# A change to a kernel

A Trainium2 kernel in raw Bass. Each change is traced through the code before it is run; then its result is given, and at the end why.

## The inputs

From the reference program:

~~~python
D_MODEL = 1024
BATCH = 1
SEQ = 1024
DEPTH = 1
CHUNK = 64
EPS = 1e-6
D_MIX = D_MODEL
SB_HEADS = 8
SB_HEAD_DIM = 64
SB_WIDTH = SB_HEADS * SB_HEAD_DIM
SB_QBLOCK = 128
GDN_HEADS = 4
GDN_HEAD_DIM = 128
GDN_WIDTH = GDN_HEADS * GDN_HEAD_DIM
CONV_WIDTH = 4
SB_QKV_COLS = 3 * SB_WIDTH
GDN_QKV_COLS = 3 * GDN_WIDTH
GDN_GATE_COLS = GDN_WIDTH
IN_COLS = SB_QKV_COLS + GDN_QKV_COLS + GDN_GATE_COLS + 2 * GDN_HEADS
PEER_HEADS = 8
N_KEYS = 128
N_EXPERTS = N_KEYS * N_KEYS
PEER_TOPK = 16
PEER_QDIM = 256
PEER_HALF = PEER_QDIM // 2
PEER_TOKEN_BLOCK = 128
kernel_name = "hybrid_sbattn_gdn_peer_layer"
_drawn_inputs = setup_inputs
def setup_inputs(seed: int = 0) -> dict:
    key = jax.random.key(seed)
    ks = jax.random.split(key, 18)
    f32 = jnp.float32
    nrm = lambda k, shape, sc: jax.random.normal(k, shape, f32) * sc
    dt = jnp.exp(jax.random.uniform(ks[8], (DEPTH, GDN_HEADS), f32, np.log(1e-3), np.log(1e-1)))
    return {
        "x": jax.random.normal(ks[0], (BATCH, SEQ, D_MODEL), f32),
        "norm1_w": 1.0 + nrm(ks[1], (DEPTH, D_MODEL), 0.02),
        "w_in": nrm(ks[2], (DEPTH, D_MODEL, IN_COLS), D_MODEL ** -0.5),
        "sb_q_norm_w": 1.0 + nrm(ks[3], (DEPTH, SB_HEAD_DIM), 0.02),
        "sb_k_norm_w": 1.0 + nrm(ks[4], (DEPTH, SB_HEAD_DIM), 0.02),
        "sb_out_norm_w": 1.0 + nrm(ks[5], (DEPTH, SB_WIDTH), 0.02),
        "gdn_conv_w": nrm(ks[6], (DEPTH, CONV_WIDTH, GDN_QKV_COLS), CONV_WIDTH ** -0.5),
        "gdn_a_log": jnp.log(jax.random.uniform(ks[7], (DEPTH, GDN_HEADS), f32, 1.0, 16.0)),
        "gdn_dt_bias": dt + jnp.log(-jnp.expm1(-dt)),
        "gdn_out_norm_w": 1.0 + nrm(ks[9], (DEPTH, GDN_HEAD_DIM), 0.02),
        "w_out": nrm(ks[10], (DEPTH, D_MIX, D_MODEL), D_MIX ** -0.5),
        "norm2_w": 1.0 + nrm(ks[11], (DEPTH, D_MODEL), 0.02),
        "peer_w_q": nrm(ks[12], (DEPTH, D_MODEL, PEER_HEADS * PEER_QDIM), D_MODEL ** -0.5),
        "peer_sub_keys_1": nrm(ks[13], (DEPTH, PEER_HEADS, N_KEYS, PEER_HALF), PEER_HALF ** -0.5),
        "peer_sub_keys_2": nrm(ks[14], (DEPTH, PEER_HEADS, N_KEYS, PEER_HALF), PEER_HALF ** -0.5),
        "peer_u": nrm(ks[15], (DEPTH, N_EXPERTS, D_MODEL), D_MODEL ** -0.5),
        "peer_v": nrm(ks[16], (DEPTH, N_EXPERTS, D_MODEL), PEER_TOPK ** -0.5),
    }
def setup_inputs(seed=0):
    import zlib
    import numpy as np
    out = dict(_drawn_inputs(seed))
    spreads = {}
    factors = {'sb_q_norm_w': 5.4,
     'sb_k_norm_w': 6.286,
     'sb_out_norm_w': 10.346,
     'gdn_out_norm_w': 15.937,
     'norm2_w': 13.164}
    for name, (base, spread) in spreads.items():
        noise = np.random.default_rng([zlib.crc32(name.encode()), seed]).standard_normal(out[name].shape)
        drawn = base * np.exp(spread * noise) if base else spread * noise
        out[name] = __import__('jax').numpy.asarray(drawn.astype(out[name].dtype))
    for name, factor in factors.items():
        out[name] = (out[name] * factor).astype(out[name].dtype)
    return out
~~~

## The kernel

This version passes the check below. Parts that the changes do not touch are left out, as marked.

~~~python
import math
from contextlib import ExitStack
import concourse.bass as bass
from concourse import mybir
F32 = mybir.dt.float32
BF16 = mybir.dt.bfloat16
U32 = mybir.dt.uint32
ALU = mybir.AluOpType
ACT = mybir.ActivationFunctionType
AX = mybir.AxisListType
P = 128
S, D = 1024, 1024
NB = S // P
# ... lines 14 to 17 left out
SBW, GW = SBH * SBD, GH * GD
COL_SV = 2 * SBW
COL_G = 3 * SBW
COL_GATE = COL_G + 3 * GW
# ... lines 22 to 27 stand in the diff
BIG = 3e38
GELU_C = 0.044715
GELU_S = math.sqrt(2.0 / math.pi)
SEG = 2
ST = SEG * P
NSEG = NB // SEG
PAIR_COLS = {"g": COL_G, "v": COL_G + 8 * P, "s": 0, "a": COL_SV, "z": COL_GATE}
PAIRS = [("g", 0), ("s", 0), ("v", 0), ("g", 1), ("s", 1), ("a", 0), ("g", 2), ("s", 2), ("v", 1), ("g", 3), ("s", 3),
         ("a", 1), ("z", 0), ("z", 1)]
NP = len(PAIRS)
CH = [(kind, 2 * c + j) for kind, c in PAIRS for j in range(2)]
NCH = len(CH)
PW = 2
PW_FIRST = 4
RU, RV, RC = 5, 4, 6
def number(kinds, n):
    return sum(CH[m][0] in kinds for m in range(n + 1))
# ... lines 45 to 50 left out
def needs_tokens(n):
    return CH[n][0] == "v" or (CH[n][0] == "g" and CH[n][1] >= GH)
def stored(n):
    return CH[n][0] != "v"
def token_count(n):
    return sum(needs_tokens(m) for m in range(n + 1))
def stores_before(n, slot):
    return sum(stored(m) for m in range(slot, n, 4))
NORMS, CONVS, SILUS, TOKS = norm_count(NCH - 1), conv_count(NCH - 1), silu_count(NCH - 1), token_count(NCH - 1)
def v_slot(m):
    tail = m - SLOTS * (NB - 1)
    return m % RV if tail < 0 else tail % (RU + RV)
def v_filled(m):
    tail = m - SLOTS * (NB - 1)
# ... lines 65 to 67 left out
    return tail // (RU + RV) + 1 + (SLOTS * (NB - 1) // RV if slot < RV else 0)
def u_filled(k):
    return len(range(k, SLOTS * NB, RU))
def steps_before(b):
    return b * (b + 1) // 2
def loads_before(b, slot):
    return sum(len(range(slot, m + 1, 2)) for m in range(b))
def segment_before(b):
# ... lines 76 to 125 stand in the diff
    x_blk = x[0].rearrange("(n p) d -> n p d", p=P)
    out_blk = out[0].rearrange("(n p) d -> n p d", p=P)
    u_rows, v_rows = peer_u[0], peer_v[0]
    def scratch(name, shape):
        return nc.dram_tensor(name, shape, F32, kind="Internal").ap()
    d_w = scratch("d_w", (NP, P, KC * 256))
    d_qT = scratch("d_qT", (NB, P, 4, P))
    d_kT = scratch("d_kT", (NB, P, 4, P))
    d_v = scratch("d_v", (NB, P, SBW))
    d_gqT = scratch("d_gqT", (NB, P, GH, P))
    d_gkT = scratch("d_gkT", (NB, P, GH, P))
    d_gk = scratch("d_gk", (NB, P, GH, P))
    d_gv = scratch("d_gv", (NB, P, GH, P))
    d_gate = scratch("d_gate", (NB, P, GW))
    d_ab = scratch("d_ab", (NB, P, 2 * GH))
    d_subT = scratch("d_subT", (P, 2 * PH, NK))
    d_h = scratch("d_h", (NB, P, D))
    ctx = ExitStack()
    with ctx:
        def sb(name, shape, dt=F32):
            return ctx.enter_context(nc.sbuf_tensor(name, shape, dt))
        def sem(name):
            return ctx.enter_context(nc.semaphore(name))
# ... lines 149 to 157 left out
        iota16 = sb("iota16", [P, TOPK])
# ... lines 159 to 175 left out
        gates = [sb(f"gates{p}", [P, SLOTS]) for p in range(2)]
# ... lines 177 to 182 left out
        zz = ctx.enter_context(nc.psum_tensor("zz", [P, 2 * HALF], F32))
        rr = ctx.enter_context(nc.psum_tensor("rr", [P, 2 * HALF], F32))
        ox = ctx.enter_context(nc.psum_tensor("ox", [P, 2 * HALF], F32))
        va = ctx.enter_context(nc.psum_tensor("va", [P, 2 * HALF], F32))
        def bank(t, n):
            return t[:, n * HALF:(n + 1) * HALF]
        def heads(ap, h):
            return ap.rearrange("p (h c) -> p h c", h=h)
# ... lines 191 to 221 left out
        def T(n, m=1):
            return work[:, n * 512:(n + m) * 512]
        gqT, gkT, gk, gv, gate = (T(n) for n in range(5))
        subT = heads(T(0, 4), 2 * PH)
        qT, kT_t, v_t = T(5), [T(6), T(22)], [T(7), T(23)]
        x_in = T(5, 2)
        W = 8
        t_xt, t_p = T(W), T(W + 1)
        t_x = [t_xt, T(21)]
        t_dt, t_at, t_qd, t_vb, t_kbg, t_kd = (T(W + n) for n in range(2, 8))
        t_T, t_TT, t_u, t_wT, t_vn = (T(W + n) for n in range(8, 13))
        att_l, att_sp, att_u = [T(W), T(W + 3)], [T(W + 1), T(W + 4)], [T(W + 2), T(W + 5)]
        sq_att, sq_gdn = T(W + 6), T(W + 7)
        mixT = T(W, 2)
        h_sb = T(W + 2, 2)
        sq_h = T(W + 4, 2)
        hnT = T(W + 6, 2)
# ... lines 239 to 246 stand in the diff
        top_i = small[:, 256:512].bitcast(U32).rearrange("p (h c k) -> p h c k", h=PH, c=2)
        top_f = small[:, 512:768].rearrange("p (h c k) -> p h c k", h=PH, c=2)
# ... lines 249 to 255 stand in the diff
        e2 = small[:, 1408:1536].rearrange("p (h k) -> p h k", h=PH)
        g_sel = sm[:, 0:8]
        ex_in = sm[:, 8:24]
        ex = sm[:, 24:40]
# ... lines 260 to 263 left out
        gsum = sm[:, 160:168]
# ... lines 265 to 278 left out
        turned, turned_copied = sem("turned"), sem("turned_copied")
# ... lines 280 to 285 left out
        g_split, g_summed, ex_ready, ex_done = sem("g_split"), sem("g_summed"), sem("ex_ready"), sem("ex_done")
# ... lines 287 to 312 left out
        h_done, h_stored, h_squared, h_meaned, h_seeded = (sem("h_done"), sem("h_stored"), sem("h_squared"),
                                                           sem("h_meaned"), sem("h_seeded"))
        hn_done, hn_turned, hnT_act, hnT_dve = sem("hn_done"), sem("hn_turned"), sem("hnT_act"), sem("hnT_dve")
        pq_done, pq_copied, sub_in_b = sem("pq_done"), sem("pq_copied"), sem("sub_in_b")
        sc_done, sc_copied = sem("sc_done"), sem("sc_copied")
        best_shifted, best_exp = sem("best_shifted"), sem("best_exp")
# ... lines 319 to 339 left out
        def slot_of(g, j):
            if g == 0:
                return j % PW_FIRST, j // PW_FIRST
            first = len(range(j % PW, NP, PW_FIRST))
# ... lines 344 to 347 left out
        def _(sp):
# ... lines 349 to 370 left out
            def projection(g):
                b0 = SEG * g
                ahead = PW_FIRST if g == 0 else PW
                for n in range(NCH + 7):
                    m = n - 7
                    if m >= 0 and needs_tokens(m):
                        t = token_count(m) - 1
                        dst = d_gv if CH[m][0] == "v" else d_gk
                        sp.wait_ge(turned_copied, TOKS * g + t + 1)
# ... lines 380 to 387 left out
                    if 0 <= m < NCH and stored(m):
                        kind, c = CH[m]
# ... lines 390 to 394 left out
                        else:
                            dst = d_v if kind == "a" else d_gate
# ... lines 397 to 401 left out
            def projection_stored(g):
                for n in range(4):
                    sp.wait_ge(o_stored[n], 16 * stores_before(NCH, n) * (g + 1))
                for n in range(2):
                    sp.wait_ge(tok_stored[n], 16 * (TOKS // 2) * (g + 1))
                sp.wait_ge(ab_stored, 16 * SEG * (g + 1))
            def key_loads(b, j):
                t = steps_before(b) + j
                if j >= 2:
                    sp.wait_ge(z_done[0], t - 1)
# ... lines 412 to 417 stand in the diff
                    sp.wait_ge(pv_done[1], t - 1)
                sp.dma_start(v_t[j % 2], d_v[b - j]).then_inc(vj_landed[j % 2], 16)
            def mix_loads(b):
                if b:
                    sp.wait_ge(mix_done, b)
                    sp.wait_ge(sc_done, 4 * b)
                for dst, src in ((ab_in[:, :], d_ab), (gkT, d_gkT), (gqT, d_gqT), (gk, d_gk), (gv, d_gv)):
                    s2 = src[b] if len(src.shape) == 3 else src[b].rearrange("p h c -> p (h c)")
# ... lines 426 to 431 left out
            def mix_tail(b):
# ... lines 433 to 435 left out
                sp.dma_start(norm2b, norm2_w[0:1, :].to_broadcast([P, D])).then_inc(n2_landed, 16)
# ... lines 437 to 440 left out
                sp.dma_start(T(0, 4), d_subT.rearrange("p h k -> p (h k)")).then_inc(sub_in_b, 16)
                sp.wait_ge(h_done, b + 1)
                sp.dma_start(d_h[b], h_sb).then_inc(h_stored, 16)
# ... lines 444 to 452 left out
            for n, keys in enumerate((peer_sub_keys_1, peer_sub_keys_2)):
                sp.dma_start(heads(sub_in[n], PH), keys[0].rearrange("h k d -> k h d")).then_inc(sub_landed, 16)
# ... lines 455 to 460 left out
            for n in range(2):
                sp.wait_ge(sub_copied, n + 1)
                sp.dma_start(d_subT.rearrange("p (h c) k -> p h c k", c=2)[:, :, n, :],
                             heads(sub_out[n], PH)).then_inc(sub_stored, 16)
# ... lines 465 to 485 left out
            sp.wait_ge(y_stored, 64 * NB)
        @block.gpsimd
        def _(pool):
# ... lines 489 to 538 left out
            def gather_v(n):
                b, s = divmod(n, SLOTS)
                if s == 0:
                    pool.wait_ge(idxT_ready, b + 1)
                slot, times = v_slot(n), v_filled(n)
                if slot >= RV and times == 1:
                    pool.wait_ge(dotted, SLOTS * NB)
                elif b == NB - 1 and s >= RU + RV:
                    pool.wait_ge(v_used, n - RU - RV + 1)
                elif n >= RV:
                    pool.wait_ge(v_used, n - RV + 1)
                t = 32 * (s % 4) + s // 4
                g.indirect_dma_start(v_row(n), None, v_rows,
                                     bass.IndirectOffsetOnAxis(idxT[b % 3][:, t:t + 1], 0)).then_inc(
                                         v_landed[slot] if slot < RV else u_landed[slot - RV], 16)
# ... lines 554 to 564 stand in the diff
            act.preload_act_table_set("natural_log_exp_and_others")
            columns, here = [0], [-1]
            def point(*name):
                here[0] += 1
                i = here[0]
                assert POINTS[i] == name, (POINTS[i], name)
                if i in GELU:
                    act.wait_ge(gelu_arg, GELU[i] + 1)
                    a.activation(gelu_t[:, :], gelu_t[:, :], ACT.Exp, scale=-2.0 * GELU_S).then_inc(gelu_exp, 1)
                if i in TURN:
                    act.wait_ge(w_turned, TURN[i] + 1)
# ... lines 576 to 582 stand in the diff
                    h_reload(DONE[i - 3] + 1)
            def quarter_rows(rows, q):
                return rows.rearrange("(k j) (q c) -> q j k c", k=4, q=4)[q]
            def by_quarter(buf, q):
                return buf[32 * q:32 * q + 32, :].rearrange("j (k c) -> j k c", k=4)
            def h_reload(n):
                if n:
                    act.wait_ge(y_stored, 64 * n)
                act.wait_ge(h_stored, 16 * (n + 1))
# ... lines 592 to 597 left out
            def columns_to(n):
                while columns[0] < n:
                    m = columns[0]
                    columns[0] += 1
                    b, s = divmod(m, SLOTS)
                    if s == 0:
                        act.wait_ge(w_copied, b + 1)
                    if m >= RC:
                        act.wait_ge(v_used, m - RC + 1)
                    k, g = s % 4, s // 4
                    a.activation(column[:, m % RC, :], onehot[:, 31 - g:63 - g], ACT.Copy,
                                 scale=wT[b % 2][:, 32 * k + g:32 * k + g + 1]).then_inc(column_done, 1)
# ... lines 610 to 613 left out
            def projection(g):
# ... lines 615 to 620 left out
                a.activation(y8[:, 0:1], ss8[:, 0:1], ACT.Copy).then_inc(x_squared, 1)
# ... lines 622 to 634 left out
                for n in range(NCH + 9):
                    if n < NCH:
                        act.wait_ge(projected, NCH * g + n + 1)
                        if CH[n][0] in "saz":
                            if n >= 7:
                                act.wait_ge(normed, NCH * g + n - 6)
                            a.activation(s_ring[n % 7], mm_bank[n % 2], ACT.Copy).then_inc(evacuated, 1)
                        else:
# ... lines 643 to 645 left out
                            a.activation(cb[c % 2][:, 3:3 + ST], mm_bank[n % 2], ACT.Copy).then_inc(evacuated, 1)
# ... lines 647 to 685 left out
                    if 0 <= m < NCH and needs_tokens(m):
                        t = token_count(m) - 1
                        act.wait_ge(turned, TOKS * g + t + 1)
                        if t >= 2:
                            act.wait_ge(tok_stored[t % 2], 16 * ((TOKS // 2) * g + t // 2))
                        a.activation(tok_ring[t % 2], tr_bank, ACT.Copy).then_inc(turned_copied, 1)
# ... lines 692 to 700 left out
                for n in range(2):
                    act.wait_ge(tok_stored[n], 16 * (TOKS // 2) * (g + 1))
                act.wait_ge(ab_stored, 16 * SEG * (g + 1))
            def mixing(b):
                t0 = steps_before(b)
                def at(name, k):
                    if b:
                        point(name, b, k)
# ... lines 709 to 712 left out
                a.activation(t_qd, bank(zz, 0), ACT.Exp).then_inc(qd_exp, 1)
# ... lines 714 to 717 left out
                a.activation(t_T, bank(ox, 1), ACT.Copy).then_inc(tt_copied, 1)
                at("start", 2)
                for lv in range(1, 6):
                    act.wait_ge(p_done, 5 * b + lv)
                    a.activation(t_p, bank(zz, 0), ACT.Copy).then_inc(p_copied, 1)
# ... lines 723 to 725 left out
                a.activation(t_wT, bank(ox, 1), ACT.Copy).then_inc(uw_copied, 1)
# ... lines 727 to 729 left out
                if b >= 2:
                    act.wait_ge(dotted, SLOTS * (b - 1))
                a.activation(hn_t[b % 2][:, 512:1024], bank(ox, 0), ACT.Copy).then_inc(og_copied, 1)
# ... lines 733 to 749 left out
                at("mix", 0)
# ... lines 751 to 753 left out
                a.activation(mixT[:, 0:512], bank(rr, 0), ACT.Copy).then_inc(mixT_act, 1)
# ... lines 755 to 758 left out
                act.drain()
                a.activation(yh, ssh, ACT.Copy).then_inc(h_squared, 1)
                act.wait_ge(h_meaned, b + 1)
                seed(yh, msh, h_seeded)
# ... lines 763 to 781 stand in the diff
                if b >= 3:
# ... lines 783 to 789 stand in the diff
                a.activation(sub_out[n], (rr, zz)[n][:, :], ACT.Copy).then_inc(sub_copied, 1)
            for b in range(NB):
                if segment_before(b) is not None:
                    projection(segment_before(b))
                mixing(b)
            for n in range(len(POINTS)):
                if POINTS[n][0] == "last":
                    point(*POINTS[n])
            y_store(NB - 1)
        @block.vector
        def _(dve):
            v = nc.vector
            used, here = [0], [-1]
            def point(*name):
                here[0] += 1
                i = here[0]
                assert POINTS[i] == name, (POINTS[i], name)
# ... lines 807 to 815 stand in the diff
                if i + 1 in GELU:
                    b = SLOTS * (GELU[i + 1] + 1)
                dots_to(a + int(share * (b - a)))
            def spread(ap, h, n):
                return ap.unsqueeze(2).to_broadcast([P, h, n])
            def every(ap, h):
                return ap.unsqueeze(1).to_broadcast([P, h, ap.shape[1]])
            def newton(r, y, ms, a):
# ... lines 824 to 827 left out
                v.scalar_tensor_tensor(r, a, -3.0, y, ALU.add, ALU.mult)
                dve.drain()
            def one_over_one_plus(e):
                v.tensor_scalar(e, e, 1.0, BIG, ALU.add, ALU.min)
# ... lines 832 to 834 left out
            def dots_to(n):
                while used[0] < n:
                    m = used[0]
                    used[0] += 1
                    b, s = divmod(m, SLOTS)
                    dve.wait_ge(u_landed[m % RU], 16 * (m // RU + 1))
                    v.scalar_tensor_tensor(u_ring[:, m % RU, :], u_ring[:, m % RU, :], 1.0, hn_t[b % 2][:, :], ALU.mult, ALU.mult,
                                           accum_out=dots[:, s:s + 1]).then_inc(dotted, 1)
            def projection(g):
                dve.wait_ge(x_squared, g + 1)
                v.tensor_scalar(ms8, ss8, 1.0 / D, EPS, ALU.mult, ALU.add).then_inc(x_meaned, 1)
# ... lines 846 to 857 left out
                for n in range(SEG):
                    dve.wait_ge(x_turned, SEG * g + n + 1)
                    v.tensor_tensor(xT[:, 4:8, n * P:(n + 1) * P], heads(bank(rr if n else zz, 1), 4),
                                    spread(n1w[:, 4:8], 4, P), ALU.mult).then_inc(xT_dve, 1)
                for n in range(NCH + 9):
# ... lines 863 to 876 left out
                    if 0 <= m < NCH and CH[m][0] in "gvz":
                        c = silu_count(m) - 1
                        dve.wait_ge(silu_log, SILUS * g + c + 1)
                        v.scalar_tensor_tensor(e_ring[c % 2], s_ring[m % 7], 0.0, e_ring[c % 2], ALU.min,
                                               ALU.subtract).then_inc(silu_arg, 1)
# ... lines 882 to 887 left out
                    if 0 <= m < NCH:
                        kind, ck = CH[m]
# ... lines 890 to 906 left out
                        if m >= 4 and needs_tokens(m - 4):
                            dve.wait_ge(turned, TOKS * g + token_count(m - 4))
# ... lines 909 to 932 left out
                dve.wait_ge(turned_copied, TOKS * (g + 1))
                for n in range(2):
                    dve.wait_ge(tok_stored[n], 16 * (TOKS // 2) * (g + 1))
                dve.wait_ge(ab_stored, 16 * SEG * (g + 1))
            def mixing(b):
                t0 = steps_before(b)
                beta = ab_in[:, GH:2 * GH]
                mix = hn_t[b % 2][:, :]
                def at(name, k):
                    if b:
                        point(name, b, k)
                def midway(share):
                    if b:
                        between(share)
                dve.wait_ge(gdn_landed, 96 * (b + 1))
                v.tensor_copy(g_sel[0:64, 0:4], ab_in[0:64, 0:4])
                v.tensor_copy(g_sel[64:128, 4:8], ab_in[64:128, 0:4]).then_inc(g_split, 1)
# ... lines 950 to 957 left out
                v.tensor_tensor(ex_in[64:128, 4:8], ex_in[64:128, 12:16], ex_in[64:128, 0:4], ALU.subtract).then_inc(ex_ready, 1)
                v.tensor_tensor(heads(t_xt, 4), every(ident[:, :], 4), spread(ex_in[:, 0:4], 4, P), ALU.mult)
                v.tensor_tensor(heads(t_p, 4), every(ident[:, :], 4), spread(beta, 4, P), ALU.mult).then_inc(diags_ready, 1)
# ... lines 961 to 984 left out
                v.tensor_tensor(heads(t_TT, 4), every(ident[:, :], 4), heads(t_xt, 4), ALU.subtract).then_inc(tt_first, 1)
                def level(lv):
                    v.tensor_tensor(heads(t_x[lv % 2], 4), heads(t_at, 4), every(levels[:, lv, :], 4), ALU.mult).then_inc(x_ready, 1)
                level(1)
                at("start", 2)
                for lv in range(1, 6):
                    if lv < 5:
                        if lv > 1:
                            dve.wait_ge(corr_done, 5 * b + lv - 1)
# ... lines 994 to 996 left out
                        dve.wait_ge(t_corr_done, 4 * b + lv)
                        v.tensor_tensor(t_T, t_T, bank(zz, 1), ALU.subtract).then_inc(t_ready, 1)
                    dve.wait_ge(corr_done, 5 * b + lv)
                    v.tensor_tensor(t_TT, t_TT, bank(rr, 0), ALU.subtract).then_inc(tt_ready, 1)
                    at("level", lv - 1)
                dve.wait_ge(uw_copied, b + 1)
                for c in range(2):
                    r = slice(64 * c, 64 * c + 64)
                    dve.wait_ge(ws_done, 2 * b + c + 1)
                    v.tensor_tensor(t_vn[r, :], t_u[r, :], bank(zz, 0)[r, :], ALU.subtract).then_inc(vn_ready, 1)
# ... lines 1007 to 1014 left out
                for j in range(b + 1):
                    t, first = t0 + j, j == 0
                    for hg in range(2):
# ... lines 1018 to 1027 left out
                        v.scalar_tensor_tensor(att_u[hg], bank(zz, hg), 0.0, att_l[hg], ALU.min,
                                               ALU.subtract).then_inc(z_used[hg], 1)
# ... lines 1030 to 1051 left out
                v.tensor_scalar(ms12[:, 8:12], ss12[:, 8:12], 1.0 / GD, EPS, ALU.mult, ALU.add).then_inc(o_meaned, 1)
# ... lines 1053 to 1059 left out
                v.tensor_tensor(mix[:, 512:1024], mix[:, 512:1024], gate, ALU.mult).then_inc(mix_done, 1)
                dve.wait_ge(mix_turned, b + 1)
                v.tensor_copy(mixT[:, 512:1024], bank(rr, 1)).then_inc(mixT_dve, 1)
# ... lines 1063 to 1066 left out
                v.tensor_tensor(h_sb, zz[:, :], x_in, ALU.add).then_inc(h_done, 1)
                dve.wait_ge(h_squared, b + 1)
                v.tensor_scalar(msh, ssh, 1.0 / D, EPS, ALU.mult, ALU.add).then_inc(h_meaned, 1)
                dve.wait_ge(h_seeded, b + 1)
                newton(rh, yh, msh, ah)
                v.tensor_scalar(rh, rh, -0.5, None, ALU.mult)
                dve.drain()
                dve.wait_ge(n2_landed, 16 * (b + 1))
                v.scalar_tensor_tensor(mix, h_sb, rh, norm2b, ALU.mult, ALU.mult).then_inc(hn_done, 1)
# ... lines 1076 to 1084 stand in the diff
                    for h, c in four:
                        v.max(top_v[:, h, c, 0:8], sc[:, h, c, :])
                    dve.drain()
                    for h, c in four:
                        v.max_index(top_i[:, h, c, 0:8], top_v[:, h, c, 0:8], sc[:, h, c, :])
                    dve.drain()
                    midway(0.5)
                    for h, c in four:
                        v.match_replace(sc[:, h, c, :], top_v[:, h, c, 0:8], sc[:, h, c, :], -BIG)
                    dve.drain()
                    for h, c in four:
                        v.max(top_v[:, h, c, 8:16], sc[:, h, c, :])
# ... lines 1097 to 1109 stand in the diff
                        v.max(best[:, h, 0:8], flat[:, h, :])
                    dve.drain()
                    for h in hs:
                        v.max_index(ci[:, h, 0:8], best[:, h, 0:8], flat[:, h, :])
                    dve.drain()
                    midway(0.5)
                    for h in hs:
                        v.match_replace(flat[:, h, :], best[:, h, 0:8], flat[:, h, :], -BIG)
                    dve.drain()
                    for h in hs:
                        v.max(best[:, h, 8:16], flat[:, h, :])
# ... lines 1121 to 1159 stand in the diff
                dve.drain()
                v.tensor_scalar(gelu_t[:, :], gelu_t[:, :], GELU_C, 1.0, ALU.mult, ALU.add)
                dve.drain()
                v.tensor_tensor(gelu_t[:, :], gelu_t[:, :], dots[:, :], ALU.mult)
# ... lines 1164 to 1171 left out
                v.tensor_tensor(act_w[:, :], gelu_t[:, :], gates[b % 2][:, :], ALU.mult).then_inc(act_done, 1)
            def add_rows(b):
                dve.wait_ge(h_back, 64 * (b + 1))
                dve.wait_ge(v_used, SLOTS * (b + 1))
                v.tensor_tensor(y_buf[:, :], va[:, :], y_buf[:, :], ALU.add).then_inc(y_done, 1)
# ... lines 1177 to 1180 left out
            for b in range(NB):
                if segment_before(b) is not None:
                    projection(segment_before(b))
                mixing(b)
            for n in range(len(POINTS)):
                if POINTS[n][0] == "last":
                    point(*POINTS[n])
        @block.tensor
        def _(pe):
            t_ = nc.tensor
            summed_v, here, unread = [0], [-1], []
            def point(*name):
                here[0] += 1
                i = here[0]
                assert POINTS[i] == name, (POINTS[i], name)
                rows_to(V_ROWS[i])
                if i in TURN:
                    pe.wait_ge(act_done, TURN[i] + 1)
                    turn(bank(ox, FREE[i]), act_w, 1).then_inc(w_turned, 1)
                    unread.append(TURN[i])
            def between(share):
                a, b = V_ROWS[here[0]] if here[0] >= 0 else 0, V_ROWS[here[0] + 1]
                rows_to(a + int(share * (b - a)))
            def weights_read():
                while unread:
                    pe.wait_ge(w_copied, unread.pop() + 1)
            def mm(out_, lhsT, rhs, start=True, stop=True):
                return t_.matmul(out_, lhsT, rhs, start=start, stop=stop, skip_group_check=True)
# ... lines 1209 to 1212 left out
            def rows_to(n):
                while summed_v[0] < n:
                    m = summed_v[0]
                    summed_v[0] += 1
                    b, s = divmod(m, SLOTS)
# ... lines 1218 to 1235 left out
            def projection(g):
                for n in range(SEG):
                    pe.wait_ge(x_scaled, SEG * g + n + 1)
                    turn((rr if n else zz)[:, :], x_seg[:, n, :], KC).then_inc(x_turned, 1)
                pe.wait_ge(xT_act, SEG * (g + 1))
                pe.wait_ge(xT_dve, SEG * (g + 1))
                for n in range(NCH + 9):
                    if n < NCH:
                        kind, c = CH[n]
# ... lines 1245 to 1256 left out
                    if 0 <= m < NCH and CH[m][0] in "gs":
# ... lines 1258 to 1261 left out
                        mm(ss_bank[c % 3], (ones if CH[m][0] == "g" else mean64)[:, :], sq_ring[c % 2]).then_inc(summed, 1)
                    m = n - 7
                    if 0 <= m < NCH and needs_tokens(m):
# ... lines 1265 to 1267 left out
                        if t:
                            pe.wait_ge(turned_copied, TOKS * g + t)
# ... lines 1270 to 1280 left out
                pe.wait_ge(turned_copied, TOKS * (g + 1))
                pe.wait_ge(ab_sum, g + 1)
                pe.wait_ge(ab_exp, g + 1)
            def mixing(b):
                t0 = steps_before(b)
                def at(name, k):
                    if b:
                        point(name, b, k)
                def midway(share):
                    if b:
                        between(share)
                weights_read()
                pe.wait_ge(g_split, b + 1)
                mm(bank(ox, 1)[:, 0:4], upto[:, :], ab_in[:, 0:4])
                mm(bank(ox, 1)[:, 4:12], ones[:, :], g_sel).then_inc(g_summed, 1)
# ... lines 1296 to 1298 left out
                mm(bank(zz, 1), ones[:, :], t_p).then_inc(spread_done, 1)
                four(bank(rr, 0), gkT, gkT)
                four(bank(rr, 1), gkT, gqT).then_inc(pairs_done, 1)
# ... lines 1302 to 1305 left out
                for lv in range(1, 6):
                    pe.wait_ge(x_ready, 5 * b + lv)
                    if lv == 1:
                        pe.wait_ge(tt_copied, b + 1)
                    else:
                        pe.wait_ge(t_ready, 4 * b + lv - 1)
                    four(bank(zz, 0), t_x[lv % 2], t_T).then_inc(p_done, 1)
                    midway(0.5)
                    pe.wait_ge(p_copied, 5 * b + lv)
                    if lv > 1:
                        pe.wait_ge(tt_ready, 5 * b + lv - 1)
                    if lv < 5:
                        four(bank(zz, 1), t_TT, t_p).then_inc(t_corr_done, 1)
                    four(bank(rr, 0), t_p, t_TT).then_inc(corr_done, 1)
# ... lines 1320 to 1358 left out
                for j in range(b + 1):
                    t, first = t0 + j, j == 0
                    for hg in range(2):
                        pe.wait_ge(sp_done[hg], t + 1)
                        mm(bank(rr, hg), later[:, :], att_sp[hg], first, True).then_inc(later_done[hg], 1)
# ... lines 1364 to 1366 left out
                    for hg in range(2):
                        pe.wait_ge(arg_done[hg], t + 1)
                        mm(bank(rr, hg), rest[:, :], att_sp[hg], False, True).then_inc(rest_done[hg], 1)
# ... lines 1370 to 1380 left out
                turn(rr[:, :], hn_t[b % 2], KC).then_inc(mix_turned, 1)
# ... lines 1382 to 1386 left out
                for n in range(2):
                    for k in range(KC):
                        last = mm(bank(zz, n), mixT[:, k * P:(k + 1) * P], w_out_sb[:, k, n * HALF:(n + 1) * HALF],
# ... lines 1390 to 1392 left out
                    at("out", n)
                pe.wait_ge(hn_done, b + 1)
                turn(rr[:, :], hn_t[b % 2], KC).then_inc(hn_turned, 1)
                at("hn", 0)
# ... lines 1397 to 1403 stand in the diff
                            last = mm(heads(bank(pair[q // 2], q % 2), 4)[:, c, :], w_q_sb[:, k, col:col + P],
                                      hnT[:, k * P:(k + 1) * P], k == 0, k == KC - 1)
                        if c == 1:
# ... lines 1407 to 1420 stand in the diff
                turn(bank(zz, 1), idx_f, 1).then_inc(idx_turned, 1)
                pe.wait_ge(idxT_ready, b + 1)
            pe.wait_ge(consts, 4)
# ... lines 1424 to 1427 left out
            for n in range(2):
                turn((rr, zz)[n][:, :], sub_in[n], PH).then_inc(sub_turned, 1)
            pe.wait_ge(sub_copied, 2)
            for b in range(NB):
                if segment_before(b) is not None:
                    projection(segment_before(b))
                mixing(b)
            for n in range(len(POINTS)):
                if POINTS[n][0] == "last":
# ... lines 1437 to 1440 left out
def kernel(**inputs):
# ... lines 1442 to 1446 left out
    for name in _INS:
        a = np.ascontiguousarray(inputs[name])
        arrays[f"in_{name}"] = a
        args.append(nc.dram_tensor(f"in_{name}", a.shape, mybir.dt.from_np(a.dtype), kind="ExternalInput").ap())
# ... lines 1451 to 1454 left out
~~~

## The check

Each version is built for the chip and then run in the instruction-level simulator with its race detector on. The run must end, and the outputs must be finite and agree with the reference within bounds. A version can fail by a data race, a semaphore race, a deadlock, NaN or inf, wrong values, a read of memory that it has not written, or a refusal by the build. The simulator fills memory that was never written with NaN and refuses most reads of bytes that still belong to an earlier tile. The race detector takes semaphore waits and drains, with what follows from them, as order. Queue order serves between TensorE's matmuls and transposes, except in the row-tile case below; on another engine it does not order a compute instruction's write after an earlier compute instruction's read, whatever the distance. It also counts as data races, when nothing orders them, two engines on one PSUM bank and 32-partition quadrant, reads included; two matmuls from different row tiles of one tiling mode into one bank and quadrant; and two Pool instructions in which different Q7 cores both read or both write the same 16 partitions, the cores being counted from each operand's start partition. A wait on an engine's compute instruction covers its earlier compute instructions. Most reads of SBUF or PSUM bytes last written under another tensor's name are refused, padding included.

## Change 1, to the kernel above

~~~diff
--- before.py
+++ after.py
@@ -22,6 +22,7 @@
 COL_AB = COL_GATE + GW
 PH, NK, TOPK = 8, 128, 16
 SLOTS = PH * TOPK
+NCAND = 4 * TOPK + (TOPK - 4) * 4
 EPS = 1e-6
 HALF = 512
 NEG = -1e30
@@ -76,50 +77,75 @@
     return b // SEG if b >= 2 and b % SEG == 0 else None
 def token_turn_pending(n):
     return any(0 <= m < NCH and needs_tokens(m) for m in (n - 7,))
+STAGES = (("start", 0, 1.0, 2.0, 0), ("start", 1, 4.0, 5.0, 0), ("start", 2, 3.0, 1.5, 0), ("level", 4, 1.5, 1.5, 0),
+          ("level", 4, 3.5, 1.5, 0), ("state", 0, 1.5, 1.5, None), ("state", 1, 3.0, 1.5, None), ("key", None, 4.0, 2.0, 1),
+          ("mix", 0, 1.0, 8.0, 1), ("out", 0, 6.0, 1.5, 1), ("out", 1, 5.0, 6.0, 1), ("hn", 0, 2.0, 1.5, 1),
+          ("pq", 0, 6.0, 1.5, 1), ("pq", 1, 6.0, 1.5, 1), ("pq", 2, 3.0, 1.5, 1), ("pq", 3, 3.0, 1.5, 1),
+          ("score", 0, 1.0, 4.0, 1), ("top", 0, 1.0, 5.0, 1), ("top", 1, 1.0, 5.0, 1), ("top", 2, 1.0, 5.0, 1),
+          ("top", 3, 1.0, 5.0, 1), ("top", 4, 1.0, 5.0, 1))
+STEP_U = {"g": 1.2, "s": 2.6, "v": 1.8, "a": 3.2, "z": 2.9}
 def points():
     for b in range(1, NB):
         if segment_before(b) is not None:
             for n in range(NCH + 9):
-                yield ("p", segment_before(b), n), 5.0 if n < NCH else 1.5, None if token_turn_pending(n) else 1
-        for name, count, weight, free in (("start", 3, 6.0, 0), ("level", 5, 6.0, 0), ("state", 2, 7.0, None),
-                                          ("key", b + 1, 9.0, 1), ("mix", 1, 8.0, 1), ("out", 2, 10.0, 1), ("hn", 1, 8.0, 1),
-                                          ("pq", 4, 9.0, 1), ("score", 1, 6.0, 1), ("top", 8, 6.0, 1)):
-            for k in range(count):
-                yield (name, b, k), weight, free
-LEAD = 8
-FIRST, LAST = 100, SLOTS * (NB - 1) - 8
+                yield (("p", segment_before(b), n), *((STEP_U[CH[n][0]], 1.9) if n < NCH else (0.7, 1.0)),
+                       None if token_turn_pending(n) else 1)
+        for name, k, u, v, free in STAGES:
+            if name == "key":
+                for j in range(b + 1):
+                    yield (name, b, j), u, v, free
+            elif (name, k) == ("level", 4) and u == 1.5:
+                for lv in range(4):
+                    yield (name, b, lv), u, v, free
+            else:
+                yield (name, b, k), u, v, free
+V_END = SLOTS * (NB - 2) + 12
 def table():
-    names, rows, free = [], [], []
-    at, ends = 0.0, {0: 0.0}
-    for name, weight, bank in points():
-        at += weight
+    names, u, v, free = [], [], [], []
+    for name, du, dv, bank in points():
         names.append(name)
-        rows.append(at)
+        u.append((u[-1] if u else 0) + du)
+        v.append((v[-1] if v else 0) + dv)
         free.append(bank)
-        if name[0] == "top" and name[2] == 7:
-            ends[name[1]] = at
-    for i, x in enumerate(rows):
-        if x <= ends[1]:
-            t = FIRST * x / ends[1]
-        else:
-            t = FIRST + (LAST - FIRST) * (x - ends[1]) / (ends[NB - 1] - ends[1])
-        rows[i] = min(int(t), SLOTS * next(b for b in ends if x <= ends[b]))
-    k = 0
-    while rows[-1] < SLOTS * (NB + 1) + LEAD:
-        rows.append(rows[-1] + 2)
-        names.append(("last", k))
-        free.append(1)
-        k += 1
-    u = [min(t, SLOTS * NB) for t in rows]
-    gelu = {next(i for i, t in enumerate(u) if t >= SLOTS * (b + 1)): b for b in range(NB)}
-    turns, of = {}, {}
+    ends = [i for i, name in enumerate(names) if name[0] == "top" and name[2] == 4]
+    first, last = u[ends[0]], u[ends[-1]]
+    at_u = []
+    for i, x in enumerate(u):
+        t = SLOTS * x / first if i <= ends[0] else SLOTS + SLOTS * (NB - 2) * (x - first) / (last - first)
+        at_u.append(min(round(t), SLOTS * (1 + sum(e < i for e in ends))))
+    while at_u[-1] < SLOTS * NB:
+        at_u.append(at_u[-1] + 2)
+    n_last = len(at_u) - len(u)
+    at_u += [SLOTS * NB] * (SLOTS + n_last)
+    names += [("last", k) for k in range(len(at_u) - len(u))]
+    free += [1] * (len(at_u) - len(u))
+    gelu = {next(i for i, t in enumerate(at_u) if t >= SLOTS * (b + 1)): b for b in range(NB)}
+    turns = {}
     for i, b in gelu.items():
-        j = next(j for j in range(i + 1, len(u)) if free[j] is not None)
-        turns[j] = b
-    v = [max(0, min(t - SLOTS - LEAD, SLOTS * sum(j < i for j in turns))) for i, t in enumerate(rows)]
-    done = {next(i for i, n in enumerate(v) if n >= SLOTS * (b + 1)): b for b in range(NB)}
-    return names, u, v, gelu, turns, done, free
+        turns[next(j for j in range(i + 1, len(at_u)) if free[j] is not None)] = b
+    start = v[min(turns)]
+    at_v = []
+    for i in range(len(at_u)):
+        t = V_END * (v[i] - start) / (v[-1] - start) if i < len(v) else at_v[-1] + 2
+        at_v.append(max(0, min(round(t), SLOTS * sum(j < i for j in turns))))
+    done = {next(i for i, n in enumerate(at_v) if n >= SLOTS * (b + 1)): b for b in range(NB)}
+    cut = next(i for i, n in enumerate(at_v) if n == SLOTS * NB) + 4
+    return names[:cut], at_u[:cut], at_v[:cut], gelu, turns, done, free[:cut]
 POINTS, U_ROWS, V_ROWS, GELU, TURN, DONE, FREE = table()
+def issue_order():
+    u = v = 0
+    for i in range(len(POINTS)):
+        u0, v0, u1, v1 = u, v, U_ROWS[i], V_ROWS[i]
+        while u < u1 or v < v1:
+            if v == v1 or (u < u1 and (u - u0) * (v1 - v0) <= (v - v0) * (u1 - u0)):
+                yield "u", u
+                u += 1
+            else:
+                yield "v", v
+                v += 1
+ORDER = list(issue_order())
+def u_before(m):
+    return sum(kind == "u" for kind, n in ORDER[:ORDER.index(("v", m))])
 def hybrid_layer_kernel(nc, x, norm1_w, w_in, sb_q_norm_w, sb_k_norm_w, sb_out_norm_w, gdn_conv_w,
                         gdn_a_log, gdn_dt_bias, gdn_out_norm_w, w_out, norm2_w, peer_w_q,
                         peer_sub_keys_1, peer_sub_keys_2, peer_u, peer_v, out):
@@ -239,8 +265,10 @@
         norm2b = T(W + 8, 2)
         pqT = heads(T(W + 8, 4), 2 * PH)
         sc = T(W, 4).rearrange("p (h c k) -> p h c k", h=PH, c=2)
-        cand = T(W + 4, 4).rearrange("p (h i j) -> p h i j", h=PH, i=TOPK)
-        hot = T(W + 8, 4).rearrange("p (h k j) -> p h k j", h=PH, k=TOPK)
+        flat = T(W + 4, 2)[:, 0:PH * NCAND].rearrange("p (h n) -> p h n", h=PH)
+        cand_a = flat[:, :, 0:64].rearrange("p h (i j) -> p h i j", i=4)
+        cand_b = flat[:, :, 64:NCAND].rearrange("p h (i j) -> p h i j", i=12)
+        hot = T(W + 8, 4).rearrange("p (j h k) -> p j h k", h=PH, k=TOPK)
         state = state_t[:, :]
         small = T(21, 3)
         top_v = small[:, 0:256].rearrange("p (h c k) -> p h c k", h=PH, c=2)
@@ -249,7 +277,8 @@
         best = small[:, 768:896].rearrange("p (h k) -> p h k", h=PH)
         ci_flat = small[:, 896:1024].bitcast(U32)
         ci = ci_flat.rearrange("p (h k) -> p h k", h=PH)
-        ci_hi = small[:, 1024:1152].bitcast(U32)
+        ci_hi, ci_q = small[:, 1024:1152].bitcast(U32), T(W + 4, 2)[:, 896:1024].bitcast(U32)
+        at_f, i_f = small[:, 256:384], small[:, 384:512]
         idx_f = small[:, 1152:1280]
         ci_f = idx_f.rearrange("p (h k) -> p h k", h=PH)
         e1 = small[:, 1280:1408].rearrange("p (h k) -> p h k", h=PH)
@@ -412,6 +441,7 @@
                     sp.wait_ge(z_done[1], t - 1)
                 elif j == 1:
                     sp.wait_ge(idx_turned, b)
+                    sp.wait_ge(g_split, b + 1)
                 sp.dma_start(kT_t[j % 2], d_kT[b - j].rearrange("p h c -> p (h c)")).then_inc(k_landed[j % 2], 16)
                 if j >= 2:
                     sp.wait_ge(pv_done[0], t - 1)
@@ -554,11 +584,11 @@
             pool.wait_ge(sub_stored, 32)
             for n in range(PW, PW_FIRST):
                 pool.wait_ge(w_saved[n], 16 * len(range(n, NP, PW_FIRST)))
-            for n in range(SLOTS * (NB + 1) + LEAD):
-                if n < SLOTS * NB:
+            for kind, n in ORDER:
+                if kind == "u":
                     gather_u(n)
-                if n >= SLOTS + LEAD:
-                    gather_v(n - SLOTS - LEAD)
+                else:
+                    gather_v(n)
         @block.scalar
         def _(act):
             a = nc.scalar
@@ -576,7 +606,8 @@
                     a.activation(wT[TURN[i] % 2][:, :], bank(ox, FREE[i])[:, 0:P], ACT.Copy).then_inc(w_copied, 1)
                     if TURN[i] == 0:
                         h_reload(0)
-                columns_to(V_ROWS[min(i + 1, len(POINTS) - 1)])
+                columns_to(V_ROWS[i])
+                columns_to(min(V_ROWS[min(i + 1, len(POINTS) - 1)], V_ROWS[i] + RC))
                 if i - 1 in DONE:
                     y_store(DONE[i - 1])
                 if i - 3 in DONE and DONE[i - 3] + 1 < NB:
@@ -763,19 +794,23 @@
                 at("hn", 0)
                 act.wait_ge(hn_turned, b + 1)
                 a.activation(hnT[:, 0:512], bank(rr, 0), ACT.Copy).then_inc(hnT_act, 1)
+                act.wait_ge(h_stored, 16 * (b + 1))
+                def scores_of(q):
+                    act.wait_ge(sc_done, 4 * b + q + 1)
+                    a.activation(sc[:, 2 * q:2 * q + 2, :, :],
+                                 bank(zz if q < 2 else rr, q % 2).rearrange("p (h c k) -> p h c k", h=2, c=2),
+                                 ACT.Copy).then_inc(sc_copied, 1)
                 for q in range(4):
+                    if q >= 2:
+                        scores_of(q - 2)
                     act.wait_ge(pq_done, 4 * b + q + 1)
                     a.activation(pqT[:, 4 * q:4 * q + 4, :], heads(bank(zz if q < 2 else rr, q % 2), 4),
                                  ACT.Copy).then_inc(pq_copied, 1)
                     at("pq", q)
+                scores_of(2)
+                scores_of(3)
                 at("score", 0)
-                act.wait_ge(h_stored, 16 * (b + 1))
                 for q in range(4):
-                    act.wait_ge(sc_done, 4 * b + q + 1)
-                    a.activation(sc[:, 2 * q:2 * q + 2, :, :],
-                                 bank(zz if q < 2 else rr, q % 2).rearrange("p (h c k) -> p h c k", h=2, c=2),
-                                 ACT.Copy).then_inc(sc_copied, 1)
-                for q in range(7):
                     at("top", q)
                 act.wait_ge(best_shifted, b + 1)
                 a.activation(best, best, ACT.Exp).then_inc(best_exp, 1)
@@ -783,7 +818,7 @@
                     act.wait_ge(v_used, SLOTS * (b - 2))
                 act.wait_ge(idx_turned, b + 1)
                 a.activation(idxT[b % 3][:, :], bank(zz, 1)[:, 0:P], ACT.Copy).then_inc(idxT_ready, 1)
-                at("top", 7)
+                at("top", 4)
             projection(0)
             for n in range(2):
                 act.wait_ge(sub_turned, n + 1)
@@ -807,9 +842,11 @@
                 if i in GELU:
                     dots_to(SLOTS * (GELU[i] + 1))
                     weights(GELU[i])
+                if i in DONE:
+                    if DONE[i] + 1 < NB:
+                        dots_to(u_before(SLOTS * (DONE[i] + 1)))
+                    add_rows(DONE[i])
                 dots_to(U_ROWS[i])
-                if i in DONE:
-                    add_rows(DONE[i])
             def between(share):
                 i = here[0]
                 a, b = U_ROWS[i] if i >= 0 else 0, U_ROWS[i + 1]
@@ -1076,9 +1113,8 @@
                 at("hn", 0)
                 dve.wait_ge(hn_turned, b + 1)
                 v.tensor_copy(hnT[:, 512:1024], bank(rr, 1)).then_inc(hnT_dve, 1)
-                for q in range(4):
-                    at("pq", q)
-                at("score", 0)
+                at("pq", 0)
+                at("pq", 1)
                 for q in range(4):
                     four = [(h, c) for h in (2 * q, 2 * q + 1) for c in range(2)]
                     dve.wait_ge(sc_copied, 4 * b + q + 1)
@@ -1097,13 +1133,19 @@
                     dve.drain()
                     for h, c in four:
                         v.max_index(top_i[:, h, c, 8:16], top_v[:, h, c, 8:16], sc[:, h, c, :])
-                    at("top", q)
-                dve.drain()
-                v.tensor_tensor(cand, top_v[:, :, 0, :].unsqueeze(3).to_broadcast([P, PH, TOPK, TOPK]),
-                                top_v[:, :, 1, :].unsqueeze(2).to_broadcast([P, PH, TOPK, TOPK]), ALU.add)
+                    if q < 2:
+                        at("pq", 2 + q)
+                    elif q == 2:
+                        at("score", 0)
+                    else:
+                        at("top", 0)
+                dve.drain()
+                for part, ranks, n in ((cand_a, slice(0, 4), TOPK), (cand_b, slice(4, TOPK), 4)):
+                    shape = [P, PH, part.shape[2], n]
+                    v.tensor_tensor(part, top_v[:, :, 0, ranks].unsqueeze(3).to_broadcast(shape),
+                                    top_v[:, :, 1, 0:n].unsqueeze(2).to_broadcast(shape), ALU.add)
                 v.tensor_copy(top_f, top_i)
                 dve.drain()
-                flat = T(W + 4, 4).rearrange("p (h n) -> p h n", h=PH)
                 for q in range(2):
                     hs = range(4 * q, 4 * q + 4)
                     for h in hs:
@@ -1121,39 +1163,45 @@
                     dve.drain()
                     for h in hs:
                         v.max_index(ci[:, h, 8:16], best[:, h, 8:16], flat[:, h, :])
-                    at("top", 4 + q)
+                    at("top", 1 + q)
                 dve.drain()
                 v.tensor_copy(gsum, best[:, :, 0])
                 v.tensor_scalar(ci_hi, ci_flat, 4, None, ALU.logical_shift_right)
+                v.tensor_scalar(ci_q, ci_flat, 2, None, ALU.logical_shift_right)
+                v.tensor_copy(at_f, ci_flat)
                 dve.drain()
                 v.tensor_tensor(best, best, spread(gsum, PH, TOPK), ALU.subtract).then_inc(best_shifted, 1)
-                for table, which, e in ((0, ci_hi, e1), (1, ci_flat, e2)):
-                    if table:
-                        dve.drain()
-                        v.tensor_scalar(ci_flat, ci_flat, TOPK - 1, None, ALU.bitwise_and)
-                        dve.drain()
-                    v.tensor_copy(ci_f, which.rearrange("p (h k) -> p h k", h=PH))
+                v.tensor_copy(idx_f, ci_hi)
+                v.tensor_copy(i_f, ci_q)
+                dve.drain()
+                v.scalar_tensor_tensor(i_f, i_f, -12.0, idx_f, ALU.add, ALU.max)
+                dve.drain()
+                def ranked(rank, c, e):
+                    for n in range(TOPK):
+                        v.scalar_tensor_tensor(hot[:, n, :, :], heads(rank, PH), float(n),
+                                               top_f[:, :, c, n:n + 1].to_broadcast([P, PH, TOPK]), ALU.is_equal, ALU.mult)
                     dve.drain()
-                    v.tensor_tensor(hot, ci_f.unsqueeze(3).to_broadcast([P, PH, TOPK, TOPK]),
-                                    iota16[:, :].unsqueeze(1).unsqueeze(1).to_broadcast([P, PH, TOPK, TOPK]), ALU.is_equal)
-                    dve.drain()
-                    v.tensor_tensor(hot, hot, top_f[:, :, table, :].unsqueeze(2).to_broadcast([P, PH, TOPK, TOPK]), ALU.mult)
-                    dve.drain()
-                    v.tensor_reduce(e, hot, AX.X, ALU.add)
-                    if table == 0:
-                        at("top", 6)
-                    else:
-                        midway(0.8)
-                dve.wait_ge(best_exp, b + 1)
-                v.tensor_reduce(gsum, best, AX.X, ALU.add)
-                dve.drain()
-                v.reciprocal(gsum, gsum)
-                dve.drain()
-                v.tensor_tensor(gates[b % 2][:, :].rearrange("p (h k) -> p h k", h=PH), best, spread(gsum, PH, TOPK), ALU.mult)
+                    v.tensor_reduce(e, hot.rearrange("p j h k -> p h k j"), AX.X, ALU.add)
+                v.tensor_scalar(idx_f, i_f, 4.0, 48.0, ALU.mult, ALU.add)
+                dve.drain()
+                v.scalar_tensor_tensor(idx_f, i_f, 16.0, idx_f, ALU.mult, ALU.min)
+                dve.drain()
+                v.tensor_tensor(at_f, at_f, idx_f, ALU.subtract)
+                ranked(i_f, 0, e1)
+                at("top", 3)
+                dve.drain()
+                ranked(at_f, 1, e2)
+                dve.drain()
                 v.scalar_tensor_tensor(idx[b % 2][:, :].rearrange("p (h k) -> p h k", h=PH), e1, float(NK), e2,
                                        ALU.mult, ALU.add)
                 v.scalar_tensor_tensor(ci_f, e1, float(NK), e2, ALU.mult, ALU.add).then_inc(idx_ready, 1)
-                at("top", 7)
+                dve.wait_ge(best_exp, b + 1)
+                v.tensor_reduce(gsum, best, AX.X, ALU.add)
+                dve.drain()
+                v.reciprocal(gsum, gsum)
+                dve.drain()
+                v.tensor_tensor(gates[b % 2][:, :].rearrange("p (h k) -> p h k", h=PH), best, spread(gsum, PH, TOPK), ALU.mult)
+                at("top", 4)
             def weights(b):
                 dve.drain()
                 v.tensor_tensor(gelu_t[:, :], dots[:, :], dots[:, :], ALU.mult)
@@ -1397,7 +1445,16 @@
                 pe.wait_ge(hnT_act, b + 1)
                 pe.wait_ge(hnT_dve, b + 1)
                 pair = (zz, rr)
+                def scores_of(q):
+                    pe.wait_ge(pq_copied, 4 * b + q + 1)
+                    for c in range(4):
+                        last = mm(heads(bank(pair[q // 2], q % 2), 4)[:, c, :], pqT[:, 4 * q + c, :], subT[:, 4 * q + c, :])
+                    last.then_inc(sc_done, 1)
                 for q in range(4):
+                    if q == 2:
+                        pe.wait_ge(sub_in_b, 16 * (b + 1))
+                    if q >= 2:
+                        scores_of(q - 2)
                     for c in range(4):
                         col = (4 * q + c) * P
                         for k in range(KC):
@@ -1407,14 +1464,10 @@
                             midway(0.5)
                     last.then_inc(pq_done, 1)
                     at("pq", q)
-                pe.wait_ge(sub_in_b, 16 * (b + 1))
-                for q in range(4):
-                    pe.wait_ge(pq_copied, 4 * b + q + 1)
-                    for c in range(4):
-                        last = mm(heads(bank(pair[q // 2], q % 2), 4)[:, c, :], pqT[:, 4 * q + c, :], subT[:, 4 * q + c, :])
-                    last.then_inc(sc_done, 1)
+                scores_of(2)
+                scores_of(3)
                 at("score", 0)
-                for q in range(8):
+                for q in range(5):
                     at("top", q)
                 pe.wait_ge(sc_copied, 4 * b + 4)
                 pe.wait_ge(idx_ready, b + 1)
~~~

### Trace

1. The diff, hunk by hunk.
   - `NCAND` = 4·16 + 12·4 = 112 is added.
   - `STAGES`, `STEP_U`, `points()`, `table()`, `ORDER` and `u_before` replace the old row schedule. They give `U_ROWS`, `V_ROWS`, `GELU`, `TURN`, `DONE`.
   - `flat`, `cand_a`, `cand_b`, `hot`, `ci_q`, `at_f`, `i_f` are new views of `work`.
   - `key_loads` at j == 1 gains a wait on `g_split`.
   - Pool gathers follow `ORDER`.
   - ACT columns look ahead at most `RC` = 6. Score copies are interleaved with query copies (`sc`, `pqT`, banks zz/rr), and the top points become five.
   - DVE `point` calls `dots_to(u_before(...))` and `add_rows` before `dots_to(U_ROWS[i])`.
   - DVE top-k uses 112 candidates, `ranked` replaces the 16×16 one-hot, and the gates move after `idx_ready`.
   - PE interleaves `scores_of` with the query matmuls.

2. Candidate arithmetic. A pair of ranks (i, j) can be in the top 16 only if (i+1)(j+1) ≤ 16. For i ≥ 4 that means j ≤ 2, and `cand_b` keeps j < 4. The position is p = 16i + j for i < 4 and 64 + 4(i−4) + j otherwise. `max(p//4 − 12, p//16)` gives 0 at p = 0, 3 at 63, 4 at 64 and 15 at 111. The base `min(16i, 4i + 48)` gives 48 at i = 3, 64 at 4 and 108 at 15. Both agree, so the decoding closes.

3. Buffers. `flat` takes 896 of the 1024 columns of T(12,2), and `ci_q` the last 128. `hnT` is T(14,2), so PE may still read it. `at_f` and `i_f` cover `top_i` (small 256:512), whose last read, `v.tensor_copy(top_f, top_i)`, is followed by `dve.drain()`. `hot` covers `pqT`; DVE has by then met `sc_copied` 4b+4, which follows `sc_done` and so the reads of `pqT`. `idx_f`, `gsum` and `hot` are rewritten only after drains. These close.

4. Scores in PSUM. PE writes zz bank 0 for scores 0 after `pq_copied` 4b+1. Query chunk 2 goes to rr bank 0. Scores 2 wait for `pq_copied` 4b+3. ACT writes `sc` over `mixT` after `hn_turned`, and over `h_sb` after the moved `h_stored` wait. Order holds.

5. `gates` now reads `best`, in T(22), after `idx_ready`. Could `kT_t[1]` overwrite it? `sp.wait_ge(g_split, b + 1)` is met by the first DVE group of the next mixing, after the gates. Whether SP issues `mix_loads(b)` before `key_loads(b, 1)`, and where projection buffers lie, is left out.

6. The u schedule in numbers. Block b costs 60 + 4(b+1), and a projection 62 + 9·0.7 = 68.3. Block 1 gives `first` = 68. Blocks 2 to 7 give 140.3, 76, 148.3, 84, 156.3, 92, in all 696.9, so a unit is 768/696.9 = 1.102 rows. Block 3 ends at offset 216.3, row 128 + 238.4 → 366. Block 2's 128 dots end at row 384, so `GELU[2]` falls in the projection before block 4. Its steps g, g, s, s, v, v, g, g, s, s cost 1.2, 1.2, 2.6, 2.6, 1.8, 1.8, 1.2, 1.2, 2.6, 2.6. At n = 7 the row is 381, at n = 8 384, at n = 9 387, at n = 10 (an "a" step, 3.2) 391. Hence `GELU[2]` is n = 8. At n = 9, m = 2 is an "s" chunk, so no token turn is pending and `TURN[2]` is n = 9.

7. The v schedule. A block costs 71 + 2(b+1), and a projection 28·1.9 + 9 = 62.2. From the first turn, the first projection point of block 2, the total is 676.7, or 1.1526 rows a unit. Block 3 ends at 216.3 units, row 249. The projection of block 4 gives n = 0: 251.5, n = 1: 253.7, n = 2: 255.9 → 256. So `DONE[1]` is n = 2. Only turns 0 and 1 lie before n = 9 (turn 1 follows `GELU[1]`, reached at "hn" of block 2). The clip `SLOTS * sum(j < i for j in turns)` therefore holds v at 256 through n = 9, where j < i is still false for turn 2. At n = 10 it is 237.2·1.1526 → 273.

8. What is `u_before(256)` then? The element `("v", 256)` is issued in interval n = 10, with u0 = 387, u1 = 391, v0 = 256, v1 = 273. The first test 0 ≤ 0 yields u 387; the next, 1·17 ≤ 0, fails and yields v 256. So `u_before(256)` = 388.

9. DVE at n = 2. `if i in DONE` calls `dots_to(u_before(SLOTS * (DONE[i] + 1)))`, that is `dots_to(388)`, although `GELU[2]` is six points later. Rows 384 to 387 give `divmod` b = 3, s = 0 to 3, and write `accum_out=dots[:, s:s+1]`. `dots` has one set of columns with no parity, so block 2's columns 0 to 3 are overwritten. At n = 8, `dots_to(SLOTS * (GELU[i] + 1))` = `dots_to(384)` does nothing, since `used` is already 388. `weights(2)` then forms `v.tensor_tensor(gelu_t[:, :], dots[:, :], dots[:, :], ALU.mult)` from block 3's dots in those columns, times block 2's `gates`.

10. Does a hang come before this? Pool must deliver u up to 387 while DVE stands at n = 2. Before v 256 it issues only u below 388 and v below 256. PE sums rows to 256 at its own n = 2, and DVE consumes the dots itself. Block 3's indices were made at its end. `add_rows(1)` then needs `v_used` 256, which PE supplies. No cycle appears on the printed lines.

11. Is the damage seen? Slots 0 to 3 are head 0's four highest-ranked experts for tokens 256 to 383. Their activations are GELU of another token's dots, finite and unrelated. `norm2_w` carries a factor of about 13, so dots are large and the expert sum is a large part of the output. The same clip can recur before block 6, where the u schedule lags again (row 622 against 640 at the end of block 5).

12. Remaining places. At "top" 4 PE needs columns that ACT issues at "top" 3; the step is 5·1.1526 = 5.8, at most 6 rows, within `RC`. `idxT[b % 3]` waits `v_used` 128(b−2); v stands near 249 and 414 at the ends of blocks 3 and 4, against 128 and 256. Both close.

13. Weighing. The overwrite of `dots` follows from the schedule's arithmetic and occurs on every timing, with semaphores satisfied and values finite. The unseen projection buffers and SP order leave a possible race or hang, only as a residue. The forecast is wrong values, first in block 2's tokens.

Verdict before the run: it gives wrong values (chance of passing: 6 in 100).

### Result

The version deadlocked.

~~~text
DeadlockException: Deadlock detected!
simulate(): machine quiescent with 10 timeline(s) still parked — deadlock:
  Core 0: PL waits for DVE, DVE waits for PL.
  Core 0: PL is stuck at I-7570 (EventSemaphore, just before kernel.py:567): idx_ready (Sem233) is 7 and must be >= 8. DVE I-20976 (TensorScalarPtr, kernel.py:1197) would add 1, but comes 61 instructions after I-20912, where DVE is stuck.
  Core 0: DVE is stuck at I-20912 (TensorScalarPtr, kernel.py:878): u_landed1 (Sem237) is 2864 and must be >= 2880. PL I-7573 (DMACopy, kernel.py:567) would add 16, but comes 2 instructions after I-7570, where PL is stuck; 39 more instructions would add to it.
  Core 0: PE is stuck at I-31254 (Matmult, kernel.py:1259): idx_ready (Sem233) is 7 and must be >= 8. DVE I-20976 (TensorScalarPtr, kernel.py:1197) would add 1, but comes 61 instructions after I-20912, where DVE is stuck.
  Core 0: ACT is stuck at I-13437 (DMACopy, kernel.py:628): y_done (Sem254) is 5 and must be >= 6. DVE I-20919 (TensorTensor, kernel.py:1224) would add 1, but comes 4 instructions after I-20912, where DVE is stuck; 2 more instructions would add to it.
  Core 0: SP is stuck at I-32798 (UnconditionalBranch, just after ke
~~~

## Trying a fix

DVE waits for `u_landed1` 2880 = 16·180, the dot of row 5·179 + 1 = 896, block 7's first. PL must see `idx_ready` 8 before gathering it; DVE adds that 61 instructions later. `V_END` = 780 puts v at 780, 774.2, 768.5 at "top" 4, 3, 2 of block 7, so `DONE[5]` is "top" 2. The clip delays v 768 until after `TURN[6]`, the first "last" point, giving `u_before(768)` = 899. The added `dots_to(u_before(...))` demands those dots before the indices exist. Step 9 found this overrun at `DONE[1]`; step 10 missed this cycle. `add_rows` needs only v 767 issued, so count before that row: it never exceeds `U_ROWS[i]`. Separately, `cut` + 4 likely stores block 7 twice; + 1 ends `POINTS` at `DONE[7]`. The SP line is cut.

~~~diff
--- before.py
+++ after.py
@@ -130,5 +130,5 @@
         at_v.append(max(0, min(round(t), SLOTS * sum(j < i for j in turns))))
     done = {next(i for i, n in enumerate(at_v) if n >= SLOTS * (b + 1)): b for b in range(NB)}
-    cut = next(i for i, n in enumerate(at_v) if n == SLOTS * NB) + 4
+    cut = next(i for i, n in enumerate(at_v) if n == SLOTS * NB) + 1
     return names[:cut], at_u[:cut], at_v[:cut], gelu, turns, done, free[:cut]
 POINTS, U_ROWS, V_ROWS, GELU, TURN, DONE, FREE = table()
@@ -845,5 +845,5 @@
                 if i in DONE:
                     if DONE[i] + 1 < NB:
-                        dots_to(u_before(SLOTS * (DONE[i] + 1)))
+                        dots_to(u_before(SLOTS * (DONE[i] + 1) - 1))
                     add_rows(DONE[i])
                 dots_to(U_ROWS[i])
~~~

The last v row a finished block needs is issued within the interval of `DONE[i]`, so the early dots stay within `U_ROWS[i]`: at "top" 2 they stop below 896, and block 2's `dots` survive until `weights(2)`. Block 7 is stored once, by the final `y_store(NB - 1)`. Less look-ahead could expose another wait cycle, and the tail after block 7 has not run yet. Races that the deadlock hid are the main risk. A pass is likelier than not. Chance of passing: 72 in 100.

The patched version passed the check.

The run confirms that the deadlock is gone and values agree; the patched version was not run on a chip. The second hunk cures the fault and adds no wait. It gives up only dots past the needed row. No run tested the first hunk alone. Both calls of `y_store` for block 7 are printed, but its body is left out, so the effect of a double store is a guess. The overwrite of `dots` was never seen as wrong values.

## Why change 1 failed

The rule that decides the case comes from the code's own semaphores: an engine may not wait for a row whose producer waits on something that the same engine issues later.

Before the change, DVE ran only `dots_to(U_ROWS[i])` ahead of `add_rows`, and `at_u`'s predecessor was clipped at the blocks whose indices exist. The added call took its row from `ORDER` and so bypassed that clip. A chip would hang too; the Trainium skill, in "Debugging Trainium Hangs", lists unsatisfiable waits as a cause of hangs.

The trace in hindsight. Step 10 went wrong: "No cycle appears on the printed lines" was tested only at `DONE` 1, where block 3's indices already exist. The same call was never evaluated at `DONE` 5, where step 8's method shows the cycle. Step 13 inherited the error in calling every semaphore satisfied.

Steps 6 to 9 recount correctly. The overwrite of `dots` follows from the code and comes earlier in the run, but the hang ended the run before any comparison of values. The patched version removes it, since its early dots stay within `U_ROWS[i]`. Step 11's estimate of the output error was not run either. The faulty line was therefore found, but not the consequence that the check reports.

To carry over. When a schedule change makes one engine consume ahead to a computed row, evaluate that row at every block, the last included, and check whether the row's producer waits on something the same engine issues later. Check also whether the bound names the last row needed or the first row after it.
